# A change to a kernel

A Trainium2 kernel in raw Bass for eight cores. Each change is traced through the code before it is run; then its result is given, and at the end why.

## The inputs

From the reference program:

~~~python
D_MODEL = 1024
BATCH = 16
SEQ = 2048
DEPTH = 2
HEAD_DIM_A = 64
N_HEADS_A = 6
D_A = N_HEADS_A * HEAD_DIM_A
HEAD_DIM_B = 96
N_HEADS_B = 4
D_B = N_HEADS_B * HEAD_DIM_B
POOL_WINDOWS = (2, 4, 8, 16)
N_GROUPS_C = len(POOL_WINDOWS)
GROUP_DIM_C = 64
D_C = N_GROUPS_C * GROUP_DIM_C
D_MIX = D_A + D_B + D_C
D_IN = 2 * D_A + 2 * D_B + D_C
CONV_WIDTH = 31
CHUNK = 128
D_FF = ((8 * D_MODEL // 3 + 255) // 256) * 256
RMS_EPS = 1e-6
LN_EPS = 1e-5
kernel_name = "hybrid_conv_gmlp_pool_block"
def setup_inputs(seed: int = 0) -> dict:
    key = jax.random.key(seed)
    ks = jax.random.split(key, 20)
    n = lambda k, shape, s: jax.random.normal(k, shape, jnp.float32) * s
    L = DEPTH
    return {
        "x": n(ks[0], (BATCH, SEQ, D_MODEL), 1.0),
        "norm1_g": 1.0 + n(ks[1], (L, D_MODEL), 0.02),
        "w_in": n(ks[2], (L, D_MODEL, D_IN), D_MODEL ** -0.5),
        "conv_w": n(ks[3], (L, CONV_WIDTH, D_A), CONV_WIDTH ** -0.5),
        "conv_b": n(ks[4], (L, D_A), 0.01),
        "conv_ln_g": 1.0 + n(ks[5], (L, D_A), 0.02),
        "conv_ln_b": n(ks[6], (L, D_A), 0.01),
        "w_pw": n(ks[7], (L, D_A, D_A), D_A ** -0.5),
        "sg_ln_g": 1.0 + n(ks[8], (L, D_B), 0.02),
        "sg_ln_b": n(ks[9], (L, D_B), 0.01),
        "w_s": n(ks[10], (L, N_HEADS_B, CHUNK, CHUNK), CHUNK ** -0.5),
        "b_s": 1.0 + n(ks[11], (L, N_HEADS_B, CHUNK), 0.02),
        "w_pool": n(ks[12], (L, N_GROUPS_C, GROUP_DIM_C, GROUP_DIM_C), GROUP_DIM_C ** -0.5),
        "pool_scale": 1.0 + n(ks[13], (L, D_C), 0.02),
        "w_out": n(ks[14], (L, D_MIX, D_MODEL), D_MIX ** -0.5),
        "norm2_g": 1.0 + n(ks[15], (L, D_MODEL), 0.02),
        "w_gate_up": n(ks[16], (L, D_MODEL, 2 * D_FF), D_MODEL ** -0.5),
        "w_down": n(ks[17], (L, D_FF, D_MODEL), D_FF ** -0.5),
        "final_g": 1.0 + n(ks[18], (D_MODEL,), 0.02),
    }
~~~

## The kernel

This version passes the check below. Parts that the changes do not touch are left out, as marked.

~~~python
import numpy as np
import concourse.bass as bass
import concourse.mybir as mybir
from concourse.bass_utils import run_bass_kernel_spmd
F32 = mybir.dt.float32
BF16 = mybir.dt.bfloat16
AF = mybir.ActivationFunctionType
ALU = mybir.AluOpType
D = 1024
S = 2048
NT = 512
NJ = S // NT
NTC = S // 128
DA = 384
DB = 384
DC = 256
# ... lines 17 to 20 left out
CW = 31
ZH = 16
W = ZH + NT
NB = S // 32
NG = DA // 4
# ... lines 26 to 28 left out
CHUNKS = [(0, 6), (6, 6), (12, 6), (18, 4)]
LASTC = len(CHUNKS) - 1
# ... lines 31 to 37 left out
PV_G1, PV_G2, PV_LNG, PV_LNB, PV_PS, PV_SGG, PV_SGB, NPV = 0, 8, 16, 19, 22, 24, 27, 30
PIECES = [[(0, 64, 0), (64, 32, 0), (96, 32, 1)], [(0, 64, 1), (64, 64, 2)], [(0, 32, 2), (32, 32, 3), (64, 64, 3)]]
BSROWS = [(0, 0, 96, 0), (0, 96, 32, 1), (1, 0, 64, 1), (1, 64, 64, 2), (2, 0, 32, 2), (2, 32, 96, 3)]
class Count:
    def __init__(self, nc, name, values, step=1):
        self.sem = nc.alloc_semaphore(name)
        self.step = step
        self.n = 0
        self.known = bool(values.get("complete"))
        self.values = values.setdefault(name, {})
    def up(self, *event):
        self.n += self.step
        self.values[event] = self.n
        return self.sem
    def at(self, *event):
        return self.values[event] if self.known else self.values.get(event, self.step)
class Banks:
    def __init__(self, values, counts):
        self.known = bool(values.get("complete"))
        self.of = values.setdefault("bank_of", {})
# ... lines 58 to 66 left out
        self.of[group] = i
# ... lines 68 to 70 left out
        return i, self.counts[name].sem, self.counts[name].at("bank", *prev)
    def free(self, name, *group):
        self.freed[group] = name
        return self.counts[name].up("bank", *group)
    def __call__(self, *group):
        return self.of[group] if self.known else self.of.get(group, 0)
def build_pass(nseq, L, values):
    nc = bass.Bass("TRN2", target_bir_lowering=False)
    def din(name, shape):
        return nc.dram_tensor(name, list(shape), F32, kind="ExternalInput").ap()
    x_d = din("x", [nseq, S, D])
    norm1_g_d = din("norm1_g", [L, D])
    w_in_d = din("w_in", [L, D, DIN])
    conv_w_d = din("conv_w", [L, CW, DA])
    conv_b_d = din("conv_b", [L, DA])
    conv_ln_g_d = din("conv_ln_g", [L, DA])
    conv_ln_b_d = din("conv_ln_b", [L, DA])
    w_pw_d = din("w_pw", [L, DA, DA])
    sg_ln_g_d = din("sg_ln_g", [L, DB])
    sg_ln_b_d = din("sg_ln_b", [L, DB])
# ... lines 91 to 93 left out
    pool_scale_d = din("pool_scale", [L, DC])
    w_out_d = din("w_out", [L, D, D])
    norm2_g_d = din("norm2_g", [L, D])
# ... lines 97 to 101 left out
    ck_d = nc.dram_tensor("ck_scratch", [L, 128, 64 * NG], BF16).ap()
    top = nc.sbuf_top
    cur = [(nc.sbuf_base + 31) // 32 * 32]
    def alloc(name, shape, dt, at=None):
# ... lines 106 to 119 left out
    pv = alloc("pv", [128, L, 32], F32)
# ... lines 121 to 140 left out
    w_ag = alloc("w_ag", [128, 8, 768], BF16, rG())
# ... lines 142 to 180 left out
    cn = [alloc("cn%d" % i, [128, 4, DA], BF16, c) for i in range(2)]
# ... lines 182 to 187 left out
    ck = [alloc("ck0", [128, 64, NG], BF16, rA()), alloc("ck1", [128, 64, NG], BF16, rH(16384))]
    ckG = alloc("ckG", [128, 64, NG], BF16, rG())
# ... lines 190 to 192 left out
    band = alloc("band", [128, 96], BF16, c)
    wl4 = alloc("wl4", [128, L, NG], BF16, c)
    stg = [alloc("stg0", [128, 24, 2, 128], BF16, rD()), alloc("stg1", [128, 24, 2, 128], BF16, rR(12512))]
# ... lines 196 to 198 left out
    pvst = [alloc("pvst%d" % i, [32, 128], F32, c) for i in range(L)]
    wlF = alloc("wlF", [128, L, NG], F32, c)
    bank = [nc.alloc_psum_tensor("bank%d" % i, [128, 512], F32) for i in range(8)]
    bankb = [b[:].bitcast(BF16) for b in bank]
    pe_ = Count(nc, "pe", values)
    dv_ = Count(nc, "dve", values)
    ac_ = Count(nc, "act", values)
    gp_ = Count(nc, "pool", values)
    counts = {"pe": pe_, "dve": dv_, "act": ac_, "pool": gp_}
    BK = Banks(values, counts)
# ... lines 209 to 215 stand in the diff
    d_bs = Count(nc, "dma_bs", values, 16 * 6)
# ... lines 217 to 223 stand in the diff
    d_wo = Count(nc, "dma_wo", values, 16 * 3)
    d_p = [Count(nc, "dma_p%d" % i, values, 16 * (16 if i < NJ - 1 else 8)) for i in range(NJ)]
    d_ph = Count(nc, "dma_p_half", values, 16 * 8)
    d_ct = [Count(nc, "dma_ct%d" % i, values, 16 * 16) for i in range(NJ)]
    d_toe = [Count(nc, "dma_toe%d" % i, values, 16) for i in range(NTOE)]
    d_ring = [Count(nc, "dma_ring%d" % i, values, 32) for i in range(NRING)]
    d_wd = Count(nc, "dma_wd", values, 16)
    SL = [(s, l) for s in range(nseq) for l in range(L)]
    def prev_of(s, l):
        if l > 0:
            return (s, l - 1)
        return (s - 1, L - 1) if s > 0 else None
# ... lines 236 to 248 left out
    def conv_at(s, l, j, kind, i):
        table = CONV_AT_FIRST if s == 0 and l == 0 else CONV_AT
        return table.index((j, kind, i)) if (j, kind, i) in table else None
# ... lines 252 to 255 left out
    def pvc(l, i):
        return pv[:, l, i:i + 1]
    def y_pieces(e, j, parts, sem):
        for b in parts:
            for c4 in range(4):
# ... lines 261 to 266 stand in the diff
            if sem is not None:
                e.wait_ge(sem, v)
            return i
        def run(out, pairs):
            ins = None
            for n, (a, b) in enumerate(pairs):
                ins = e.matmul(out, a, b, start=(n == 0), stop=(n == len(pairs) - 1))
            return ins
        def norm_tr(tag, tc):
            i = group("T", tag, tc)
# ... lines 277 to 280 left out
            for k in range(8):
                ins = e.transpose(bankb[i][:, k * 128:(k + 1) * 128], hb_of(tag, tc)[:, k * 128:(k + 1) * 128], identb[:])
            ins.then_inc(pe_.up("T", tag, tc), 1)
        def ag(s, l, tc):
            j, q = tc // 4, tc % 4
# ... lines 286 to 293 stand in the diff
            i = group("ws", s, l)
            e.wait_ge(d_ws.sem, d_ws.at(s, l))
            for h in range(4):
                ins = e.transpose(bankb[i][:, h * 128:(h + 1) * 128], wsst[:, h, :], identb[:])
            ins.then_inc(pe_.up("ws", s, l), 1)
        def row_sums(s, l):
            i = group("rsum", s, l)
            e.wait_ge(gp_.sem, gp_.at("wsT", s, l))
            for c in range(3):
                for r0, n, h in PIECES[c]:
                    ins = e.matmul(bank[i][r0:r0 + n, c * 128:(c + 1) * 128], onesb[:, 0:n], wsT[:, h, :], start=True,
                                   stop=True)
            ins.then_inc(pe_.up("rsum", s, l), 1)
        def prep_w(s, l):
            e.wait_ge(d_wpw.sem, d_wpw.at(s, l))
            for o in range(3):
                i = group("pwT", s, l, o)
                for ic in range(3):
                    ins = e.transpose(bankb[i][:, ic * 128:(ic + 1) * 128], wpw[:, ic, o * 128:(o + 1) * 128], identb[:])
                ins.then_inc(pe_.up("pwT", s, l, o), 1)
            i = group("plT", s, l)
            e.wait_ge(d_wpl.sem, d_wpl.at(s, l))
            for m in range(2):
                ins = e.transpose(bankb[i][:, m * 128:(m + 1) * 128], wpl[:, m, :], identb[:])
            ins.then_inc(pe_.up("plT", s, l), 1)
        def fold_w(s, l):
            e.wait_ge(d_wo.sem, d_wo.at(s, l))
            e.wait_ge(ac_.sem, ac_.at("bank", "plT", s, l))
            for h in range(2):
                hc = slice(h * 512, (h + 1) * 512)
                for ic in range(3):
                    i = group("wa", s, l, h, ic)
# ... lines 326 to 330 left out
        def spatial(s, l, j):
            e.wait_ge(ac_.sem, ac_.at("vn", s, l, j, 3))
            for c in range(3):
                i = group("s", s, l, j, c)
                for q in range(4):
                    for r0, n, h in PIECES[c]:
                        ins = e.matmul(bank[i][r0:r0 + n, q * 128:(q + 1) * 128],
                                       vn[:, q, c * 128 + r0:c * 128 + r0 + n], wsT[:, h, :], start=True, stop=True)
                ins.then_inc(pe_.up("s", s, l, j, c), 1)
        def conv(s, l, n):
# ... lines 341 to 348 left out
            for half in range(2):
                sl = (2 * n + half) % NTOE
                e.wait_ge(d_toe[sl].sem, d_toe[sl].at(s, l, 2 * n + half))
                for g4 in range(4):
# ... lines 353 to 356 left out
                    ins = e.matmul(o, toe[sl][:, g4, 0, :], pbuf[:, 1:NB + 1, g], start=False, stop=True)
                if half == 0:
                    ins.then_inc(pe_.up("toe", s, l, 2 * n), 1)
            ins.then_inc(pe_.up("cv", s, l, n), 1)
# ... lines 361 to 388 left out
        def ya_tr(s, l, j):
            e.wait_ge(ac_.sem, ac_.at("cn", s, l, j, 3))
            for c in range(3):
                i = group("YA", s, l, j, c)
                for q in range(4):
                    ins = e.transpose(bankb[i][:, q * 128:(q + 1) * 128], cn[j % 2][:, q, c * 128:(c + 1) * 128],
                                      identb[:])
                ins.then_inc(pe_.up("YA", s, l, j, c), 1)
        def out_proj(s, l, tc):
# ... lines 398 to 402 left out
                    e.wait_ge(ac_.sem, ac_.at("bank", "wc", s, l, 1, 1))
            for h in range(2):
                i = group("wo", s, l, tc, h)
                for n, k in enumerate((3, 4, 5, 6, 7, 0, 1, 2)):
                    if n == 5 and q == 0 and h == 0:
                        e.wait_ge(ac_.sem, ac_.at("bank", "YA", s, l, j, 2))
                    ins = e.matmul(bank[i][:], hT[:, j, k, q * 128:(q + 1) * 128], w_out[:, k, h * 512:(h + 1) * 512],
                                   start=(n == 0), stop=(n == 7))
                ins.then_inc(pe_.up("wo", s, l, tc, h), 1)
        def gate_up(s, l, f, j):
            fp, half = f // 2, f % 2
            sl = fp % NRING
            fc = slice(half * 128, half * 128 + 128)
# ... lines 416 to 418 left out
                e.wait_ge(dv_.sem, dv_.at("bank", "T", (2, s, l), 4 * j + 3))
            for t, nm in enumerate(("gate", "up")):
                i = group(nm, s, l, f, j)
                run(bank[i][:], [(ring[sl][:, t, k, fc], hT[:, j, k, :]) for k in range(8)]).then_inc(
                    pe_.up(nm, s, l, f, j), 1)
        def down(s, l, ci, tc):
            f0, nf = CHUNKS[ci]
            tok = slice(tc * 128, (tc + 1) * 128)
            if tc == 0:
                e.wait_ge(d_wd.sem, d_wd.at(s, l, ci))
            if tc % 4 == 0:
                e.wait_ge(dv_.sem, dv_.at("bank", "up", s, l, f0 + nf - 1, tc // 4))
            for h in range(2):
# ... lines 432 to 454 stand in the diff
            lead = lead_of(s, l)
# ... lines 456 to 465 stand in the diff
                        prep_w(s, l)
            if not late_fold(s, l):
                fold_w(s, l)
# ... lines 469 to 473 left out
            for tc in range(NTC):
                out_proj(s, l, tc)
                if tc % 4 == 2 and tc + 2 < NTC:
# ... lines 477 to 480 left out
            for ci, (f0, nf) in enumerate(CHUNKS):
                if ci < LASTC:
# ... lines 483 to 490 left out
                    for tc in range(NTC):
                        down(s, l, ci, tc)
                else:
                    for j in range(NJ):
                        for f in range(f0, f0 + nf):
# ... lines 496 to 499 left out
                            if nx is not None and slot >= 16 - lead_of(*nx):
# ... lines 501 to 503 left out
    def vector_engine(e):
        def norm_put(tag, tc):
            j, q = tc // 4, tc % 4
            if tag == (1, 0, 0) and tc == 8:
                e.wait_ge(d_ck.sem, d_ck.at("out"))
# ... lines 509 to 514 left out
        def glu(s, l, tc):
            j, q = tc // 4, tc % 4
            if q == 0:
                if j >= 2:
                    e.wait_ge(d_p[j - 2].sem, d_p[j - 2].at(s, l))
                elif j == 0 and prev_of(s, l) is not None:
                    e.wait_ge(pe_.sem, pe_.at("dn", *prev_of(s, l), LASTC, NTC - 1, 1))
            e.wait_ge(ac_.sem, ac_.at("bank", "g", s, l, tc))
            e.wait_ge(pe_.sem, pe_.at("a", s, l, tc))
            e.tensor_tensor(out=yst[j % 2][:, q, :], in0=sg[tc % 2][:], in1=bank[BK("a", s, l, tc)][:, 0:DA],
                            op=ALU.mult).then_inc(BK.free("dve", "a", s, l, tc), 1)
        def ln_stats(buf, src, ready, done):
            for q in range(4):
                e.wait_ge(*ready(q))
                e.bn_stats(out=buf[:, q, 0:6], in_=src[:, q, :]).then_inc(dv_.up("bn", *done, q), 1)
# ... lines 530 to 537 left out
        def ln_v(s, l, j):
            if j > 0:
                e.wait_ge(ac_.sem, ac_.at("vn", s, l, j - 1, 3))
            elif prev_of(s, l) is not None:
                e.wait_ge(ac_.sem, ac_.at("vn", *prev_of(s, l), NJ - 1, 3))
            ln_stats(lnv, vg, lambda q: (ac_.sem, ac_.at("bank", "v", s, l, j, q)), ("lnv", s, l, j))
# ... lines 544 to 548 left out
        def gate_b(s, l, j):
            for c in range(3):
                e.wait_ge(pe_.sem, pe_.at("s", s, l, j, c))
                out = hT[:, j, 3 + c, :].rearrange("p (q t) -> p q t", t=128)
                e.scalar_tensor_tensor(out=out, in0=bank[BK("s", s, l, j, c)][:].rearrange("p (q t) -> p q t", t=128),
                                       scalar=pvc(l, PV_SGG + c),
                                       in1=bT[:, c, :].unsqueeze(1).broadcast_to([128, 4, 128]),
                                       op0=ALU.mult, op1=ALU.add).then_inc(BK.free("dve", "s", s, l, j, c), 1)
            e.wait_ge(ac_.sem, ac_.at("bank", "u", s, l, j, 2))
            for c in range(3):
                e.wait_ge(dv_.sem, dv_.at("bank", "s", s, l, j, c))
                e.tensor_tensor(out=hT[:, j, 3 + c, :], in0=hT[:, j, 3 + c, :], in1=ug[:, c, :], op=ALU.mult).then_inc(
                    dv_.up("yb", s, l, j, c), 1)
        def conv_put(s, l, n):
            if n is None:
# ... lines 564 to 569 stand in the diff
                up = BK.free("dve", "cv", s, l, n) if h == 1 else dv_.up("cvp", s, l, n)
                e.tensor_tensor(out=cst[h][:, :, 8 * n:8 * n + 8], in0=src[:, 32 * h:32 * h + 32, :],
                                in1=cbT[:, 8 * n:8 * n + 8].unsqueeze(1).broadcast_to([128, 32, 8]),
                                op=ALU.add).then_inc(up, 1)
        def pool_step(s, l, j, name, ins):
            ins.then_inc(dv_.up("pb", s, l, j, name), 1)
            e.wait_ge(dv_.sem, dv_.at("pb", s, l, j, name))
        def pool_sums(s, l, j):
            e.wait_ge(ac_.sem, ac_.at("bank", "z", s, l, j, 1))
# ... lines 579 to 607 left out
        def add_x(tc, h, *grp):
            e.wait_ge(pe_.sem, pe_.at(*grp))
            xs = x[:, tc, h * 512:(h + 1) * 512]
            e.tensor_tensor(out=xs, in0=xs, in1=bank[BK(*grp)][:], op=ALU.add).then_inc(BK.free("dve", *grp), 1)
# ... lines 612 to 620 left out
        e.memset(wlF[:], 0.0).then_inc(dv_.up("wl0"), 1)
        e.memset(stg[0][:].rearrange("p g s t -> p (g s t)").bitcast(F32), 0.0).then_inc(dv_.up("stg0"), 1)
        e.memset(mcol[0:64, :], 0.0).then_inc(dv_.up("mcol0"), 1)
# ... lines 624 to 660 stand in the diff
                            op0=ALU.min).then_inc(dv_.up("cnt", m), 1)
# ... lines 662 to 668 stand in the diff
            lead = lead_of(s, l)
# ... lines 670 to 683 stand in the diff
                if j == NJ - 1:
                    ln_a(s, l, 0)
                ln_v(s, l, j)
                if j == 0:
                    e.wait_ge(pe_.sem, pe_.at("rsum", s, l))
                    e.wait_ge(d_bs.sem, d_bs.at(s, l))
                    for c in range(3):
                        up = BK.free("dve", "rsum", s, l) if c == 2 else dv_.up("bTp", s, l, c)
                        e.scalar_tensor_tensor(out=bT[:, c, :], in0=bank[BK("rsum", s, l)][:, c * 128:(c + 1) * 128],
                                               scalar=pvc(l, PV_SGB + c), in1=bT[:, c, :], op0=ALU.mult,
# ... lines 694 to 706 left out
            for tc in range(NTC):
# ... lines 708 to 720 left out
                    e.wait_ge(ac_.sem, ac_.at("bank", "gate", s, l, f, j))
                    e.wait_ge(pe_.sem, pe_.at("up", s, l, f, j))
# ... lines 723 to 753 left out
    def scalar_engine(e):
# ... lines 755 to 768 left out
        def sq_first(s, tc):
            e.wait_ge(d_x[tc].sem, d_x[tc].at(s))
            square((1, s, 0), tc)
# ... lines 772 to 777 left out
        def last_square(s, l, tc):
            e.wait_ge(dv_.sem, dv_.at("bank", "dn", s, l, LASTC, tc, 1))
            square((1, s, l + 1) if l + 1 < L else (3, s, 0), tc)
        def sig(s, l, tc):
            e.wait_ge(pe_.sem, pe_.at("g", s, l, tc))
            if tc >= 2:
                e.wait_ge(dv_.sem, dv_.at("bank", "a", s, l, tc - 2))
            elif tc == 0:
                if prev_of(s, l) is not None:
                    e.wait_ge(pe_.sem, pe_.at("dn", *prev_of(s, l), LASTC, NTC - 1, 1))
            e.activation(out=sg[tc % 2][:], in_=bank[BK("g", s, l, tc)][:, 0:DA], func=AF.Sigmoid).then_inc(
                BK.free("act", "g", s, l, tc), 1)
        def prep_s(s, l):
            e.wait_ge(pe_.sem, pe_.at("ws", s, l))
            e.activation(out=wsT[:].rearrange("p h t -> p (h t)"), in_=bankb[BK("ws", s, l)][:, 0:512],
                         func=AF.Copy).then_inc(BK.free("act", "ws", s, l), 1)
        def prep_w(s, l):
            for o in range(3):
                e.wait_ge(pe_.sem, pe_.at("pwT", s, l, o))
                e.activation(out=wpwT[:, o, :], in_=bankb[BK("pwT", s, l, o)][:, 0:DA], func=AF.Copy).then_inc(
                    BK.free("act", "pwT", s, l, o), 1)
            e.wait_ge(pe_.sem, pe_.at("plT", s, l))
            for m in range(2):
                up = BK.free("act", "plT", s, l) if m == 1 else ac_.up("plTp", s, l)
                e.activation(out=wplT[:, m, :], in_=bankb[BK("plT", s, l)][:, m * 128:(m + 1) * 128], func=AF.Copy,
                             scale=pvc(l, PV_PS + m)).then_inc(up, 1)
        def fold_w(s, l):
            for h in range(2):
                hc = slice(h * 512, (h + 1) * 512)
                e.wait_ge(pe_.sem, pe_.at("wa", s, l, h, 2))
                for ic in range(3):
                    e.activation(out=w_out[:, ic, hc], in_=bank[BK("wa", s, l, h, ic)][:], func=AF.Copy).then_inc(
                        BK.free("act", "wa", s, l, h, ic), 1)
                for m in range(2):
                    e.wait_ge(pe_.sem, pe_.at("wc", s, l, h, m))
                    e.activation(out=w_out[:, 6 + m, hc], in_=bank[BK("wc", s, l, h, m)][:], func=AF.Copy).then_inc(
                        BK.free("act", "wc", s, l, h, m), 1)
        def uvz(s, l, j):
            if j > 0:
                e.wait_ge(ac_.sem, ac_.at("vn", s, l, j - 1, 3))
            elif s == 0 and l == 0:
                e.wait_ge(d_tw[0].sem, d_tw[0].at(2))
# ... lines 820 to 825 left out
            if j > 0:
                e.wait_ge(dv_.sem, dv_.at("yc", s, l, j - 1))
                e.activation(out=zc[:, :, 0:ZH], in_=zc[:, :, NT:NT + ZH], func=AF.Copy).then_inc(
# ... lines 829 to 832 left out
            for m in range(2):
                e.wait_ge(pe_.sem, pe_.at("z", s, l, j, m))
                e.activation(out=zc[:, m, ZH:W], in_=bank[BK("z", s, l, j, m)][:], func=AF.Copy).then_inc(
                    BK.free("act", "z", s, l, j, m), 1)
# ... lines 837 to 846 left out
            for c in range(3):
                e.wait_ge(pe_.sem, pe_.at("u", s, l, j, c))
                e.activation(out=ug[:, c, :], in_=bank[BK("u", s, l, j, c)][:], func=AF.Gelu).then_inc(
                    BK.free("act", "u", s, l, j, c), 1)
# ... lines 851 to 859 left out
        def ya_put(s, l, j):
            for c in range(3):
                e.wait_ge(pe_.sem, pe_.at("YA", s, l, j, c))
                e.activation(out=hT[:, j, c, :], in_=bankb[BK("YA", s, l, j, c)][:, 0:NT], func=AF.Silu,
                             scale=pvc(l, PV_LNG + c), bias=pvc(l, PV_LNB + c)).then_inc(
                    BK.free("act", "YA", s, l, j, c), 1)
        def expand(r):
# ... lines 867 to 873 stand in the diff
                e.wait_ge(d_tw[r % 2].sem, d_tw[r % 2].at(r - 2))
            e.activation(out=stg[r % 2][96:128, :, :, 96:128],
                         in_=ck[0][96:128, :, 24 * r:24 * r + 24].rearrange("p (s t) g -> p g s t", t=32),
                         func=AF.Copy).then_inc(ac_.up("xp", r), 1)
        def toe_write(r):
            e.wait_ge(dv_.sem, dv_.at("xp", r, 2))
            e.wait_ge(ac_.sem, ac_.at("xp", r))
            e.dma_start(out=toe_d[0, 6 * r:6 * r + 6].rearrange("n p c -> p n c"),
                        in_=stg[r % 2][:].rearrange("p (n g) s t -> p n (g s t)", g=4)).then_inc(
                d_tw[r % 2].up(r), 16)
        def expand_later(n):
            if n == 0:
                e.wait_ge(d_ck.sem, d_ck.at("in"))
                e.wait_ge(gp_.sem, gp_.at("stgC"))
            if n >= 3:
                e.wait_ge(d_tw1[n % 3].sem, d_tw1[n % 3].at(n - 3))
            for c4 in range(4):
                ps = slice(32 * c4, 32 * c4 + 32)
# ... lines 892 to 917 stand in the diff
                sig(s, l, tc)
                if l > 0 and tc == 0:
                    hb_act(t1, 15)
                if l == 0:
                    nt = tc + (6 if first else 7)
                    if nt < NTC:
# ... lines 924 to 933 stand in the diff
                        prep_w(s, l)
            if not late_fold(s, l):
                fold_w(s, l)
# ... lines 937 to 942 left out
            for tc in range(NTC):
                e.wait_ge(dv_.sem, dv_.at("bank", "wo", s, l, tc, 1))
# ... lines 945 to 949 left out
                if tc % 4 == 2 and tc + 2 < NTC:
# ... lines 951 to 955 left out
            for ci, (f0, nf) in enumerate(CHUNKS):
                order = [(f, j) for f in range(f0, f0 + nf) for j in range(NJ)]
                if ci == LASTC:
                    order = [(f, j) for j in range(NJ) for f in range(f0, f0 + nf)]
                for f, j in order:
                    e.wait_ge(pe_.sem, pe_.at("gate", s, l, f, j))
                    if n >= 2:
                        e.wait_ge(dv_.sem, dv_.at("bank", "up", s, l, *hist[n - 2]))
                    hist.append((f, j))
                    e.activation(out=tt_[n % 2][:], in_=bank[BK("gate", s, l, f, j)][:], func=AF.Silu).then_inc(
                        BK.free("act", "gate", s, l, f, j), 1)
# ... lines 967 to 969 left out
                    if ci == LASTC:
# ... lines 971 to 975 left out
                        if l + 1 == L and nx is not None and slot >= 9:
                            sq_first(s + 1, slot - 9)
                            if hb_on_act((1,) + nx, slot - 9):
                                hb_act((1,) + nx, slot - 9)
            for tc in range(12, NTC):
# ... lines 981 to 983 left out
    def gpsimd_engine(e):
# ... lines 985 to 999 left out
        def hb_scale(tag, tc):
# ... lines 1001 to 1005 left out
                e.wait_ge(pe_.sem, pe_.at("T", tag, tc - 2))
            e.tensor_scalar(out=hb_of(tag, tc)[:], in0=x[:, tc, :], scalar1=rsd[:, tag[0], tc:tc + 1], scalar2=None,
# ... lines 1008 to 1016 stand in the diff
                e.dma_start(out=w_uvz[:, :, c0:c1], in_=wv[:, :, 768 + c0:768 + c1]).then_inc(d_wuvz[b].up(s, l), 16)
        def load_ws(s, l):
            e.dma_start(out=wsst[:], in_=w_s_d[l].rearrange("h t s -> t h s")).then_inc(d_ws.up(s, l), 16)
        def load_pw(s, l):
            e.memset(wpl[:], 0.0).then_inc(gp_.up("wpl0", s, l), 1)
            e.dma_start(out=wpw[:], in_=w_pw_d[l].rearrange("(k p) c -> p k c", p=128)).then_inc(d_wpw.up(s, l), 16)
            e.wait_ge(gp_.sem, gp_.at("wpl0", s, l))
            d_wpl.up(s, l)
            for g in range(4):
                m, h = g // 2, g % 2
                e.dma_start(out=wpl[64 * h:64 * h + 64, m, 64 * h:64 * h + 64], in_=w_pool_d[l, g]).then_inc(
                    d_wpl.sem, 16)
        def y_half(s, l):
            e.wait_ge(dv_.sem, dv_.at("bank", "a", s, l, NTC - 1))
            d_ph.up(s, l)
            y_pieces(e, NJ - 1, (2, 3), d_ph.sem)
        def load_wout(s, l):
            d_wo.up(s, l)
            for k0, k1 in ((0, 3), (6, 8), (3, 6)):
                e.dma_start(out=w_out[:, k0:k1, :],
                            in_=w_out_d[l, k0 * 128:k1 * 128, :].rearrange("(k p) n -> p k n", p=128)).then_inc(
                    d_wo.sem, 16)
        def load_ring(s, l, fp):
            sl = fp % NRING
            wv = w_gu_d[l].rearrange("(k p) c -> p k c", p=128)
            d_ring[sl].up(s, l, fp)
            for t in range(2):
                e.dma_start(out=ring[sl][:, t], in_=wv[:, :, t * DFF + 256 * fp:t * DFF + 256 * fp + 256]).then_inc(
# ... lines 1045 to 1052 left out
        e.memset(band[:], 0.0).then_inc(gp_.up("band0"), 1)
# ... lines 1054 to 1058 left out
        e.memset(stg[1][:].rearrange("p g s t -> p (g s t)").bitcast(F32), 0.0).then_inc(gp_.up("stg1"), 1)
# ... lines 1060 to 1065 left out
        for s, l in SL:
            t1 = (1, s, l)
            pr = prev_of(s, l)
            if pr is None:
# ... lines 1070 to 1076 left out
                e.memset(pbuf[:, 0, :], 0.0).then_inc(gp_.up("pad", s, l), 1)
                for tc in range(4, 9):
                    hb_scale(t1, tc)
# ... lines 1080 to 1089 stand in the diff
                load_ws(s, l)
                load_wout(s, l)
                if l == 0:
                    for tc in range(7, NTC):
                        hb_scale(t1, tc)
                    e.wait_ge(pe_.sem, pe_.at("T", t1, NTC - 1))
                elif s == 0:
                    for i in range(3):
                        e.wait_ge(d_tw1[i].sem, d_tw1[i].at(21 + i))
                load_pw(s, l)
            e.wait_ge(ac_.sem, ac_.at("bank", "ws", s, l))
            if l == 0 and s > 0:
                for i in range(2):
                    e.wait_ge(d_out[i].sem, d_out[i].at(s - 1, NTC - 2 + i))
            e.memset(zc[:, :, 0:ZH], 0.0).then_inc(gp_.up("zhalo", s, l), 1)
# ... lines 1105 to 1110 stand in the diff
            ln_scale("lnv", lnv, s, l, 3)
            ln_scale("lna", lna, s, l, 1)
            e.wait_ge(d_ct[0].sem, d_ct[0].at(s, l))
# ... lines 1114 to 1119 left out
            for tc in range(NTC):
# ... lines 1121 to 1124 left out
            if nx is not None:
# ... lines 1126 to 1135 left out
            for ci, (f0, nf) in enumerate(CHUNKS):
                if ci < LASTC:
                    for fp in range(f0 // 2, (f0 + nf) // 2):
                        if fp + NRING < NFP:
                            e.wait_ge(pe_.sem, pe_.at("up", s, l, 2 * fp + 1, NJ - 1))
                            load_ring(s, l, fp + NRING)
                    e.wait_ge(pe_.sem, pe_.at("dn", s, l, ci, NTC - 1, 1))
# ... lines 1143 to 1146 left out
            if l + 1 < L:
                for tc in range(NTC):
                    hb_scale((1,) + nx, tc)
            else:
                for slot in range(4, 20):
                    rstd((3, s, 0), slot - 4)
                    if nx is not None and 9 <= slot < 16:
                        hb_scale((1,) + nx, slot - 9)
    def sync_engine(e):
        def x_load(s, tc):
# ... lines 1157 to 1166 stand in the diff
                d_toe[sl].up(s, l, n), 16)
        def y_move(s, l, j):
            e.wait_ge(dv_.sem, dv_.at("bank", "a", s, l, 4 * j + 3))
            d_p[j].up(s, l)
            y_pieces(e, j, (0, 1, 2, 3) if j < NJ - 1 else (0, 1), d_p[j].sem)
        def c_move(s, l, j):
            if j == 0:
                e.wait_ge(dv_.sem, dv_.at("bank", "cv", s, l, NCV - 1))
            if j == 1:
                e.wait_ge(ac_.sem, ac_.at("bank", "wc", s, l, 1, 1))
            if j >= 2:
                e.wait_ge(ac_.sem, ac_.at("cn", s, l, j - 2, 3))
            d_ct[j].up(s, l)
            for b in range(4):
                for c4 in range(4):
# ... lines 1182 to 1215 stand in the diff
            d_cb.up(s, l)
# ... lines 1217 to 1224 stand in the diff
            e.wait_ge(dv_.sem, dv_.at("bank", "a", s, l, NTC - 1))
            for n in range(NTOE):
                toe_load(s, l, n)
# ... lines 1228 to 1232 left out
            if l + 1 < L and s == 0:
                e.wait_ge(d_ct[2].sem, d_ct[2].at(s, l))
                e.wait_ge(d_ct[3].sem, d_ct[3].at(s, l))
                e.dma_start(out=ckG[:].rearrange("p i g -> p (i g)"), in_=ck_d[1]).then_inc(d_ck.up("in"), 16)
                for n in range(24):
                    e.wait_ge(ac_.sem, ac_.at("xp1", n, 3))
                    e.dma_start(out=toe_d[1, n], in_=stgC[n % 3][:].rearrange("p g s t -> p (g s t)")).then_inc(
                        d_tw1[n % 3].up(n), 16)
            if l + 1 == L:
                e.wait_ge(ac_.sem, ac_.at("cn", s, l, NJ - 1, 3))
                e.dma_start(out=gFB[:], in_=final_g_d.partition_broadcast(128)).then_inc(d_gf.up(s), 16)
                for tc in range(NTC):
# ... lines 1245 to 1247 left out
                    if s + 1 < nseq:
                        x_load(s + 1, tc)
        for i in range(2):
            e.wait_ge(d_out[i].sem, d_out[i].at(nseq - 1, NTC - 2 + i))
# ... lines 1252 to 1259 left out
    values = {}
# ... lines 1261 to 1285 left out
~~~

## The check

Each version is built for the chip and then run in the instruction-level simulator with its race detector on. The run must end, and the outputs must be finite and agree with the reference within bounds. A version can fail by a data race, a semaphore race, a deadlock, NaN or inf, wrong values, a read of memory that it has not written, or a refusal by the build. The simulator fills memory that was never written with NaN and refuses most reads of bytes that still belong to an earlier tile.

## Change 1, to the kernel above

~~~diff
--- before.py
+++ after.py
@@ -209,7 +209,7 @@
     d_x = [Count(nc, "dma_x%d" % i, values, 16) for i in range(NTC)]
     d_out = [Count(nc, "dma_out%d" % i, values, 16) for i in range(2)]
     d_par = [Count(nc, "dma_par%d" % l, values, 16 * 7) for l in range(L)]
-    d_wl = Count(nc, "dma_wl", values, 16 * 4)
+    d_wl = [Count(nc, "dma_wl%d" % i, values, 16 * 2) for i in range(2)]
     d_tw = [Count(nc, "dma_toewr%d" % i, values, 16) for i in range(2)]
     d_tw1 = [Count(nc, "dma_toewr1_%d" % i, values, 16) for i in range(3)]
     d_ck = Count(nc, "dma_ck", values, 16)
@@ -217,7 +217,7 @@
     d_cb = Count(nc, "dma_cb", values, 16 * 4)
     d_ws = Count(nc, "dma_ws", values, 16)
     d_gf = Count(nc, "dma_gf", values, 16)
-    d_wag = [Count(nc, "dma_wag%d" % i, values, 16) for i in range(2)]
+    d_wag = Count(nc, "dma_wag", values, 16)
     d_wuvz = [Count(nc, "dma_wuvz%d" % i, values, 16) for i in range(3)]
     d_wpw = Count(nc, "dma_wpw", values, 16)
     d_wpl = Count(nc, "dma_wpl", values, 16 * 4)
@@ -261,6 +261,19 @@
                 i0 = 1 + 16 * j + b
                 e.dma_start(out=pbuf[32 * c4:32 * c4 + 32, i0:i0 + 13:4, :],
                             in_=yst[j % 2][32 * b:32 * b + 32, :, c4 * NG:(c4 + 1) * NG]).then_inc(sem, 16)
+    def wl_load(e, i):
+        d_wl[i].up()
+        for c4 in (2 * i, 2 * i + 1):
+            e.dma_start(out=wlF[32 * c4:32 * c4 + CW, :, :],
+                        in_=conv_w_d[:, :, c4 * NG:(c4 + 1) * NG].rearrange("l k g -> k l g")).then_inc(d_wl[i].sem, 16)
+    def par_load(e, l):
+        d_par[l].up()
+        srcs = [(norm1_g_d[l], PV_G1, 8), (norm2_g_d[l], PV_G2, 8), (conv_ln_g_d[l], PV_LNG, 3),
+                (conv_ln_b_d[l], PV_LNB, 3), (pool_scale_d[l], PV_PS, 2), (sg_ln_g_d[l], PV_SGG, 3),
+                (sg_ln_b_d[l], PV_SGB, 3)]
+        for src, r0, nr in srcs:
+            e.dma_start(out=pvst[l][r0:r0 + nr, :], in_=src.rearrange("(r c) -> r c", c=128)).then_inc(
+                d_par[l].sem, 16)
     def tensor_engine(e):
         def group(*name):
             i, sem, v = BK.take(*name)
@@ -286,8 +299,8 @@
             e.wait_ge(dv_.sem, dv_.at("bank", "T", (1, s, l), tc))
             for h, nm in enumerate(("a", "g")):
                 i = group(nm, s, l, tc)
-                if tc == 0:
-                    e.wait_ge(d_wag[h].sem, d_wag[h].at(s, l))
+                if tc == 0 and h == 0:
+                    e.wait_ge(d_wag.sem, d_wag.at(s, l))
                 run(bank[i][:, 0:DA], [(hT[:, j, k, q * 128:(q + 1) * 128], w_ag[:, k, h * DA:(h + 1) * DA])
                                        for k in range(8)]).then_inc(pe_.up(nm, s, l, tc), 1)
         def prep_s(s, l):
@@ -432,23 +445,24 @@
                 i = group("dn", s, l, ci, tc, h)
                 run(bank[i][:], [(act[:, fi, tok], wd[:, fi, h * 512:(h + 1) * 512]) for fi in range(nf)]).then_inc(
                     pe_.up("dn", s, l, ci, tc, h), 1)
-        e.wait_ge(dv_.sem, dv_.at("band"))
-        e.wait_ge(d_wl.sem, d_wl.at())
-        for l in range(L):
-            for n in range(13):
-                i = group("ck", l, n)
-                for idx in range(5 * n, min(5 * n + 5, 64)):
-                    o = 63 - idx % 32 - 32 * (idx // 32)
-                    for c4 in range(4):
-                        ps = slice(32 * c4, 32 * c4 + 32)
-                        ins = e.matmul(bank[i][ps, (idx - 5 * n) * NG:(idx - 5 * n + 1) * NG], band[ps, o:o + 32],
-                                       wl4[ps, l, :], start=True, stop=True)
-                ins.then_inc(pe_.up("ck", l, n), 1)
-        for l in range(L):
+        def taps(l, n):
+            i = group("ck", l, n)
+            for idx in range(5 * n, min(5 * n + 5, 64)):
+                o = 63 - idx % 32 - 32 * (idx // 32)
+                for c4 in range(4):
+                    ps = slice(32 * c4, 32 * c4 + 32)
+                    ins = e.matmul(bank[i][ps, (idx - 5 * n) * NG:(idx - 5 * n + 1) * NG], band[ps, o:o + 32],
+                                   wl4[ps, l, :], start=True, stop=True)
+            ins.then_inc(pe_.up("ck", l, n), 1)
+        def pv_tr(l):
             i = group("pv", l)
             e.wait_ge(d_par[l].sem, d_par[l].at())
             e.wait_ge(gp_.sem, gp_.at("identF"))
             e.transpose(bank[i][:, 0:NPV], pvst[l][0:NPV, :], identF[0:NPV, 0:NPV]).then_inc(pe_.up("pv", l), 1)
+        e.wait_ge(dv_.sem, dv_.at("band"))
+        for n in range(13):
+            taps(0, n)
+        pv_tr(0)
         for s, l in SL:
             t1 = (1, s, l)
             first = s == 0 and l == 0
@@ -456,10 +470,20 @@
             if first:
                 for tc in range(4):
                     norm_tr(t1, tc)
+                    if tc == 1:
+                        for n in range(3):
+                            taps(1, n)
+                for n in range(3, 7):
+                    taps(1, n)
             for tc in range(NTC):
                 ag(s, l, tc)
                 if tc + lead < NTC:
                     norm_tr(t1, tc + lead)
+                if first and tc < 2:
+                    for n in range(7 + 3 * tc, 10 + 3 * tc):
+                        taps(1, n)
+                if first and tc == 6:
+                    pv_tr(1)
                 if tc == 14:
                     prep_s(s, l)
                     if not late_fold(s, l):
@@ -564,6 +588,8 @@
                 return
             if n == 0:
                 e.wait_ge(d_cb.sem, d_cb.at(s, l))
+                if s == 0 and l == 0:
+                    e.wait_ge(d_tw[1].sem, d_tw[1].at(3))
             e.wait_ge(pe_.sem, pe_.at("cv", s, l, n))
             src = bank[BK("cv", s, l, n)][:].rearrange("p (g b) -> p b g", b=NB)
             for h in range(2):
@@ -624,37 +650,35 @@
         e.memset(mcol[64:128, :], 1.0).then_inc(dv_.up("mcol1"), 1)
         for m, p0, w in ((0, 0, 2.0), (0, 64, 4.0), (1, 0, 8.0), (1, 64, 16.0)):
             e.memset(wcol[p0:p0 + 64, m:m + 1], w).then_inc(dv_.up("wcol", m, p0), 1)
-        e.wait_ge(d_wl.sem, d_wl.at())
+        for i in range(2):
+            e.wait_ge(d_wl[i].sem, d_wl[i].at())
         e.tensor_copy(out=wl4[:], in_=wlF[:]).then_inc(dv_.up("wl4"), 1)
         e.wait_ge(gp_.sem, gp_.at("identF"))
         e.wait_ge(gp_.sem, gp_.at("band0"))
         for c4 in range(4):
             ps = slice(32 * c4, 32 * c4 + 32)
             e.tensor_copy(out=band[ps, 33:65], in_=identF[ps, 32 * c4:32 * c4 + 32]).then_inc(dv_.up("band"), 1)
-        for l in range(L):
-            for n in range(0, 13, 2):
-                w = min(5, 64 - 5 * n)
-                e.wait_ge(pe_.sem, pe_.at("ck", l, n))
-                e.tensor_copy(out=ck[l][:, 5 * n:5 * n + w, :].rearrange("p i g -> p (i g)"),
-                              in_=bank[BK("ck", l, n)][:, 0:w * NG]).then_inc(BK.free("dve", "ck", l, n), 1)
-        def expand(r):
-            if r == 0:
-                e.wait_ge(dv_.sem, dv_.at("bank", "ck", 0, 12))
-                e.wait_ge(ac_.sem, ac_.at("bank", "ck", 0, 11))
-            elif r == 1:
-                e.wait_ge(gp_.sem, gp_.at("stg1"))
-            elif r >= 2:
-                e.wait_ge(d_tw[r % 2].sem, d_tw[r % 2].at(r - 2))
-            for c4 in range(3):
-                ps = slice(32 * c4, 32 * c4 + 32)
-                e.tensor_copy(out=stg[r % 2][ps, :, :, 32 * c4:32 * c4 + 32],
-                              in_=ck[0][ps, :, 24 * r:24 * r + 24].rearrange("p (s t) g -> p g s t", t=32)).then_inc(
-                    dv_.up("xp", r, c4), 1)
-        expand(0)
-        expand(1)
-        for l in range(L):
+        def taps_put(l, n):
+            w = min(5, 64 - 5 * n)
+            e.wait_ge(pe_.sem, pe_.at("ck", l, n))
+            e.tensor_copy(out=ck[l][:, 5 * n:5 * n + w, :].rearrange("p i g -> p (i g)"),
+                          in_=bank[BK("ck", l, n)][:, 0:w * NG]).then_inc(BK.free("dve", "ck", l, n), 1)
+        def pv_put(l):
             e.wait_ge(pe_.sem, pe_.at("pv", l))
             e.tensor_copy(out=pv[:, l, 0:NPV], in_=bank[BK("pv", l)][:, 0:NPV]).then_inc(BK.free("dve", "pv", l), 1)
+        def expand(r, c4):
+            if c4 == 0 and r == 1:
+                e.wait_ge(gp_.sem, gp_.at("stg1"))
+            elif c4 == 0 and r >= 2:
+                e.wait_ge(d_tw[r % 2].sem, d_tw[r % 2].at(r - 2))
+            ps = slice(32 * c4, 32 * c4 + 32)
+            e.tensor_copy(out=stg[r % 2][ps, :, :, 32 * c4:32 * c4 + 32],
+                          in_=ck[0][ps, :, 24 * r:24 * r + 24].rearrange("p (s t) g -> p g s t", t=32)).then_inc(
+                dv_.up("xp", r, c4), 1)
+        for n in range(13):
+            taps_put(0, n)
+        pv_put(0)
+        e.wait_ge(dv_.sem, dv_.at("bank", "pv", 0))
         e.wait_ge(gp_.sem, gp_.at("iota"))
         for m in range(2):
             e.tensor_scalar(out=invc[:, m, :], in0=invc[:, m, :], scalar1=wcol[:, m:m + 1], scalar2=None,
@@ -662,7 +686,6 @@
         e.wait_ge(dv_.sem, dv_.at("cnt", 1))
         e.reciprocal(out=invc[:], in_=invc[:]).then_inc(dv_.up("invc"), 1)
         e.reciprocal(out=wcol[:], in_=wcol[:]).then_inc(dv_.up("wcol"), 1)
-        e.wait_ge(dv_.sem, dv_.at("bank", "pv", L - 1))
         for s, l in SL:
             t1 = (1, s, l)
             first = s == 0 and l == 0
@@ -670,14 +693,23 @@
             if first:
                 for tc in range(4):
                     norm_put(t1, tc)
+                    if tc in (1, 3):
+                        taps_put(1, 2 * tc - 2)
+                        taps_put(1, 2 * tc)
             for tc in range(NTC):
                 glu(s, l, tc)
                 if l == 0 and s > 0 and tc < 4:
                     final(s - 1, 12 + tc)
                 if tc + lead < NTC:
                     norm_put(t1, tc + lead)
-                if first and tc in (9, 11):
-                    expand(2 if tc == 9 else 3)
+                if first and tc < 2:
+                    for n in ((8,), (10, 12))[tc]:
+                        taps_put(1, n)
+                if first and tc < 13 and tc != 6:
+                    n = tc if tc < 6 else tc - 1
+                    expand(n // 3, n % 3)
+                if first and tc == 6:
+                    pv_put(1)
             for j in range(NJ):
                 for q in range(4):
                     conv_put(s, l, conv_at(s, l, j, "v", q))
@@ -867,7 +899,6 @@
             if r == 0:
                 e.wait_ge(dv_.sem, dv_.at("stg0"))
                 e.wait_ge(dv_.sem, dv_.at("bank", "ck", 0, 12))
-                e.wait_ge(ac_.sem, ac_.at("bank", "ck", 0, 11))
             elif r == 1:
                 e.wait_ge(gp_.sem, gp_.at("stg1"))
             elif r >= 2:
@@ -892,26 +923,27 @@
                 e.activation(out=stgC[n % 3][ps, :, :, 32 * c4:32 * c4 + 32],
                              in_=ckG[ps, :, 4 * n:4 * n + 4].rearrange("p (s t) g -> p g s t", t=32),
                              func=AF.Copy).then_inc(ac_.up("xp1", n, c4), 1)
-        for l in range(L):
-            for n in range(1, 13, 2):
-                w = min(5, 64 - 5 * n)
-                e.wait_ge(pe_.sem, pe_.at("ck", l, n))
-                e.activation(out=ck[l][:, 5 * n:5 * n + w, :].rearrange("p i g -> p (i g)"),
-                             in_=bank[BK("ck", l, n)][:, 0:w * NG], func=AF.Copy).then_inc(
-                    BK.free("act", "ck", l, n), 1)
+        def taps_put(n):
+            e.wait_ge(pe_.sem, pe_.at("ck", 1, n))
+            e.activation(out=ck[1][:, 5 * n:5 * n + 5, :].rearrange("p i g -> p (i g)"),
+                         in_=bank[BK("ck", 1, n)][:, 0:5 * NG], func=AF.Copy).then_inc(BK.free("act", "ck", 1, n), 1)
+        e.wait_ge(dv_.sem, dv_.at("wl0"))
+        wl_load(e, 1)
+        par_load(e, 0)
         for s, l in SL:
             t1 = (1, s, l)
             first = s == 0 and l == 0
             if first:
-                expand(0)
-                expand(1)
-                for tc in range(4):
-                    sq_first(s, tc)
+                sq_first(s, 0)
+                sq_first(s, 1)
                 hb_act(t1, 1)
-                toe_write(0)
+                sq_first(s, 2)
+                sq_first(s, 3)
                 hb_act(t1, 3)
-                toe_write(1)
+                taps_put(1)
                 sq_first(s, 4)
+                taps_put(3)
+                taps_put(5)
                 sq_first(s, 5)
                 hb_act(t1, 5)
             for tc in range(NTC):
@@ -924,10 +956,13 @@
                         sq_first(s, nt)
                         if hb_on_act(t1, nt):
                             hb_act(t1, nt)
-                if first and tc in (9, 11):
-                    expand(2 if tc == 9 else 3)
-                if first and tc in (10, 12):
-                    toe_write(2 if tc == 10 else 3)
+                if first and tc < 2:
+                    for n in ((7, 9), (11,))[tc]:
+                        taps_put(n)
+                if first and tc in (2, 5, 9, 12):
+                    expand((2, 5, 9, 12).index(tc))
+                if first and tc in (3, 6, 10, 13):
+                    toe_write((3, 6, 10, 13).index(tc))
                 if tc == 14:
                     prep_s(s, l)
                     if not late_fold(s, l):
@@ -1008,9 +1043,7 @@
                             op0=ALU.mult).then_inc(gp_.up("hb", tag, tc), 1)
         def load_win_ag(s, l):
             wv = w_in_d[l].rearrange("(k p) c -> p k c", p=128)
-            for h in range(2):
-                e.dma_start(out=w_ag[:, :, h * DA:(h + 1) * DA], in_=wv[:, :, h * DA:(h + 1) * DA]).then_inc(
-                    d_wag[h].up(s, l), 16)
+            e.dma_start(out=w_ag[:], in_=wv[:, :, 0:2 * DA]).then_inc(d_wag.up(s, l), 16)
         def load_win_uvz(s, l):
             wv = w_in_d[l].rearrange("(k p) c -> p k c", p=128)
             for b, (c0, c1) in enumerate(((384, 768), (768, 1024), (0, 384))):
@@ -1080,10 +1113,6 @@
                 load_win_uvz(s, l)
                 for tc in range(9, NTC):
                     hb_scale(t1, tc)
-                e.wait_ge(dv_.sem, dv_.at("xp", 3, 2))
-                e.wait_ge(ac_.sem, ac_.at("xp", 3))
-                load_wout(s, l)
-                load_pw(s, l)
             else:
                 e.wait_ge(pe_.sem, pe_.at("dn", *pr, LASTC, NTC - 1, 1))
                 e.memset(pbuf[:, 0, :], 0.0).then_inc(gp_.up("pad", s, l), 1)
@@ -1105,6 +1134,10 @@
             e.affine_select(out=wsT[:], in_=wsT[:], pattern=[[0, 4], [1, 128]], compare_op=ALU.is_ge, fill=0.0, base=0,
                             channel_multiplier=-1).then_inc(gp_.up("wsT", s, l), 1)
             y_half(s, l)
+            if pr is None:
+                e.wait_ge(ac_.sem, ac_.at("xp", 3))
+                load_pw(s, l)
+                load_wout(s, l)
             for j in range(3):
                 ln_scale("lnv", lnv, s, l, j)
             ln_scale("lna", lna, s, l, 0)
@@ -1157,10 +1190,11 @@
             e.dma_start(out=x[:, tc, :], in_=x_d[s, tc * 128:(tc + 1) * 128, :]).then_inc(d_x[tc].up(s), 16)
         def toe_load(s, l, n):
             sl = n % NTOE
-            if n == 0 and s == 0:
-                for i in range(2) if l == 0 else range(3):
-                    tw = d_tw[i] if l == 0 else d_tw1[i]
-                    e.wait_ge(tw.sem, tw.at(2 + i if l == 0 else 21 + i))
+            if s == 0 and l == 0 and n % 6 == 0:
+                e.wait_ge(d_tw[n // 6 % 2].sem, d_tw[n // 6 % 2].at(n // 6))
+            if s == 0 and l > 0 and n == 0:
+                for i in range(3):
+                    e.wait_ge(d_tw1[i].sem, d_tw1[i].at(21 + i))
             if n >= NTOE:
                 e.wait_ge(pe_.sem, pe_.at("toe", s, l, n - NTOE))
             e.dma_start(out=toe[sl][:].rearrange("p g s t -> p (g s t)"), in_=toe_d[l, n]).then_inc(
@@ -1182,34 +1216,7 @@
                     i0 = 16 * (j % 2) + b
                     e.dma_start(out=ctk[j % 2][32 * b:32 * b + 32, :, c4 * NG:(c4 + 1) * NG],
                                 in_=cst[j // 2][32 * c4:32 * c4 + 32, i0:i0 + 13:4, :]).then_inc(d_ct[j].sem, 16)
-        def par_load(l):
-            d_par[l].up()
-            srcs = [(norm1_g_d[l], PV_G1, 8), (norm2_g_d[l], PV_G2, 8), (conv_ln_g_d[l], PV_LNG, 3),
-                    (conv_ln_b_d[l], PV_LNB, 3), (pool_scale_d[l], PV_PS, 2), (sg_ln_g_d[l], PV_SGG, 3),
-                    (sg_ln_b_d[l], PV_SGB, 3)]
-            for src, r0, nr in srcs:
-                e.dma_start(out=pvst[l][r0:r0 + nr, :], in_=src.rearrange("(r c) -> r c", c=128)).then_inc(
-                    d_par[l].sem, 16)
-        e.wait_ge(dv_.sem, dv_.at("wl0"))
-        d_wl.up()
-        for c4 in range(4):
-            e.dma_start(out=wlF[32 * c4:32 * c4 + CW, :, :],
-                        in_=conv_w_d[:, :, c4 * NG:(c4 + 1) * NG].rearrange("l k g -> k l g")).then_inc(d_wl.sem, 16)
-        for tc in range(4):
-            x_load(0, tc)
-        for l in range(L):
-            par_load(l)
-        for tc in range(4, 8):
-            x_load(0, tc)
-        e.wait_ge(dv_.sem, dv_.at("bank", "ck", 1, 12))
-        e.wait_ge(ac_.sem, ac_.at("bank", "ck", 1, 11))
-        e.dma_start(out=ck_d[1], in_=ck[1][:].rearrange("p i g -> p (i g)")).then_inc(d_ck.up("out"), 16)
-        for tc in range(8, NTC):
-            x_load(0, tc)
-        for s, l in SL:
-            pr = prev_of(s, l)
-            if pr is not None:
-                e.wait_ge(pe_.sem, pe_.at("dn", *pr, LASTC, NTC - 1, 1))
+        def b_load(s, l):
             d_bs.up(s, l)
             for c, r0, n, h in BSROWS:
                 e.dma_start(out=bT[r0:r0 + n, c, :], in_=b_s_d[l, h].partition_broadcast(n)).then_inc(d_bs.sem, 16)
@@ -1217,8 +1224,25 @@
             for c4 in range(4):
                 e.dma_start(out=cbT[32 * c4:32 * c4 + 32, :],
                             in_=conv_b_d[l, c4 * NG:(c4 + 1) * NG].partition_broadcast(32)).then_inc(d_cb.sem, 16)
+        e.wait_ge(dv_.sem, dv_.at("wl0"))
+        wl_load(e, 0)
+        for tc in range(12):
+            x_load(0, tc)
+        e.wait_ge(dv_.sem, dv_.at("bank", "ck", 1, 12))
+        e.wait_ge(ac_.sem, ac_.at("bank", "ck", 1, 11))
+        e.dma_start(out=ck_d[1], in_=ck[1][:].rearrange("p i g -> p (i g)")).then_inc(d_ck.up("out"), 16)
+        for tc in range(12, NTC):
+            x_load(0, tc)
+        par_load(e, 1)
+        for s, l in SL:
+            pr = prev_of(s, l)
+            if pr is not None:
+                e.wait_ge(pe_.sem, pe_.at("dn", *pr, LASTC, NTC - 1, 1))
+                b_load(s, l)
             y_move(s, l, 0)
             y_move(s, l, 1)
+            if pr is None:
+                b_load(s, l)
             y_move(s, l, 2)
             if l == 0 and s > 0:
                 e.wait_ge(pe_.sem, pe_.at("T", (1, s, l), NTC - 1))
~~~

### Trace

1. Hunks in order.
- `d_wl` becomes two counts of step 32, and `d_wag` becomes one count of step 16.
- `wl_load(e, i)` and `par_load(e, l)` become shared helpers over wlF and pvst.
- `ag` waits `d_wag` once.
- PE: `taps(l, n)` and `pv_tr(l)`. Layer 1's 13 tap groups and its pv transpose move into the first block.
- `conv_put` gains a wait on `d_tw[1].at(3)`.
- DVE: all of ck[0], ck[1]'s even groups, `pv_put`, and `expand(r, c4)` spread over tc 0..12 (stg, ck[0]).
- ACT: ck[1]'s odd groups, half of wlF, par 0, and expand/toe_write at tc 2..13.
- Pool: one w_ag DMA; load_pw/load_wout go after `y_half`.
- Sync: `toe_load` waits in four steps, and the x, par and b loads are reordered.

2. wlF. Does PE lose the wait that covered wl4? Each `wl_load` issues two DMAs of 16, so its semaphore reaches 32 = step, and no other increment uses it. DVE waits both, copies wl4, then copies band. PE's `dv_.at("band")` resolves to the fourth band increment, a DVE count above wl4's. Both writers of wlF wait `wl0`. Covered.

3. w_ag. `wv[:, :, 0:2 * DA]` is 768 columns and w_ag is [128, 8, 768]. The cast DMA stays on GpSimd, where the Trainium skill requires it. One increment of 16 per (s, l) is met by the h == 0 wait before both "a" and "g".

4. pv. par 0 is seven DMAs on ACT and par 1 seven on sync, each to 112 = 16 * 7. `pv_tr(0)` waits `d_par[0]`, DVE copies and waits `("bank", "pv", 0)`, and norm_put follows. Was the removed wait for pv 1 needed? `pv_put(1)` runs at tc 6 of the first block. Later DVE waits on its own count, such as `("bank", "s", 0, 0, j, c)` in gate_b, lie above it, and ACT's `("bank", "a", ..)` waits from later tiles do as well. Layer 1 reads pv only after those.

5. PSUM order. The body of `take` is left out; an eight-bank rotation is taken as a trial. PE's order is ck0 0..12 (0–12), pv0 13, T0 14, T1 15, ck1 0–2 (16–18), T2 19, T3 20, ck1 3–6 (21–24), a0 25, g0 26, T4 27, ck1 7–9 (28–30), a1 31, g1 32, T5 33, ck1 10–12 (34–36).
- a0 needs ck1 1 freed: ACT does that after hb 3, which needs no transpose.
- ck1 8 needs ck1 3, which ACT frees after sq 4.
- T5 needs a0: glu 0 needs sig 0, which follows hb 5.
- ck1 12 needs ck1 7, freed by ACT at tc 0.

No backward edge appears. DVE frees 0, 2, 4, 6, 8, 10, 12 and ACT frees 1, 3, 5, 7, 9, 11, so every layer-1 group has exactly one reader.

6. ck[1] sits at H + 16384, and hT has 8192 bytes per j, so it covers j = 2 and part of j = 3. The first norm write there is tc 8, and norm_put still waits `d_ck.at("out")`. Sync issues that DMA after twelve x loads and the waits for ck1 12 (DVE tc 1) and ck1 11 (ACT tc 1). By ACT tc 1 the squares reach nt = 7, so x 8..11 suffice in hand. x 12 is first needed at ACT tc 6. No cycle.

7. expand. DVE: tc 0–2 is r 0, 3–5 is r 1, 7–9 is r 2, 10–12 is r 3. Is ck[0] complete before r 0? The pv 0 wait lies above all thirteen DVE tap copies, and ACT waits ck 0 12. r 2 at DVE tc 7 waits `d_tw[0].at(0)`, issued by ACT at tc 3 after DVE tc 2. r 3 at tc 10 waits the write from ACT tc 6. ACT tc 10 waits DVE tc 9, and ACT tc 13 waits DVE tc 12, whose sig 12 is already past. Per semaphore the second write follows the first's completion, so 16 then 32 has no mixing.

8. toe_d. Loads n = 0, 6, 12, 18 wait r = 0, 1, 2, 3, and write r holds n 6r..6r+5. Each DRAM read is ordered by a full 16-count.

9. The old n = 0 wait also ordered whatever overlays stg[1]. Two cst tiles of the indexed span [128, 32, 96 or fewer] are a likely tenant, and the new `conv_put` wait orders them. stg[0]'s tenants meet uvz's `d_tw[0].at(2)`. toe's allocation is left out; an overlap with stg cannot be excluded from the print.

10. Pool. The moved loads formerly waited both `xp 3`. Now `y_half` waits DVE's a 15, which follows xp 3 2 of tc 12, and the ACT half is waited explicitly. Can this hang? PE's `prep_w` sits at tc 14 under `if not late_fold(s, l)`. Were late_fold false for (0, 0), PE would wait `d_wpw` before ag(15), while Pool waits for a 15: a cycle. late_fold's body is left out. The old order, with w_out loaded only after expand 3 and separate first-block conv tables, fits late folding for that block. Under it, prep_w and fold_w come after the ag loop, and Pool has nothing pending on them before the loads.

11. `b_load` for the first block runs after y_move 1. Its users wait `d_bs` (96) and `d_cb` (64), and y_move 1 needs only glu 7. In later blocks it keeps its dn wait.

12. Correction to step 7: stg[1] also needs its memset. `expand(1, 0)` waits `stg1` on DVE and ACT's expand(1) does as well; stg[0]'s memset precedes on DVE's count and is waited by ACT.

13. Weighing. Every printed access has an ordering line. The riskiest new access is cst's write over stg[1] once toe_load stops waiting for everything; `e.wait_ge(d_tw[1].sem, d_tw[1].at(3))` closes it. What remains is the unseen late_fold (a hang) and toe's placement (a race). The forecast is a pass, with a hang as the main alternative.

Verdict before the run: it passes the check (chance of passing: 73 in 100).

### Result

The version passed the check. It also gave the right result on a Trainium2 chip.

## Why change 1 passed

A near version failed with a data race:

~~~text
RaceCondition: Single-core race (core 0)
WRITE(c_lo_61) without proper synchronization with prior op READ(stg1_113) that updates dma_toewr1 to 32, but this WRITE only waited on dma_toewr1 >= 16. The prior op is SDMA packets on HWDGE queue of Activation (qActDynamicHW) engines 0,1,2,3,4,5,6,7,8,9,10,11,12,13,14,15 (#12 on engine 0).
Prior Instruction I-22007 : ACT DMACopy out=[dt.bfloat16@toe_scratch_set+2359296:[[1024, 128], [131072, 6], [1, 1024]]] in=[dt.bfloat16@stg1_113_set:[[6144, 128], [1024, 6], [1, 1024]]] queue=qActDynamicHW mode=Copy oob_is_err=True cce_op=AluOpType.bypass single_packet=False ant_dge_precooked=True  update:S[dma_toewr1]+=16
[cut]
~~~

From that version to this one:

~~~diff
--- before.py
+++ after.py
@@ -589,4 +589,6 @@
             if n == 0:
                 e.wait_ge(d_cb.sem, d_cb.at(s, l))
+                if s == 0 and l == 0:
+                    e.wait_ge(d_tw[1].sem, d_tw[1].at(3))
             e.wait_ge(pe_.sem, pe_.at("cv", s, l, n))
             src = bank[BK("cv", s, l, n)][:].rearrange("p (g b) -> p b g", b=NB)
~~~

The easiest place to break was the reuse of `stg[1]` by the first conv results. `toe_write(3)` is an ACT-queue DMA that reads `stg[1]`; `d_tw[1]` reaches 16 after r = 1 and 32 after r = 3. Before this change `toe_load` at n = 0 waited both full counts, so every conv bank, and the `conv_put` that copies it, came after that read.

The change waits per group of six: n = 6 takes `d_tw[1].at(1)`, which is 16, and only n = 18 takes `d_tw[1].at(3)`, which is 32. Conv group 0 needs only loads 0 and 1, so `conv_put` can reach its store with 16 as the only known count. DVE's own `expand(3, 0)` also waits only 16.

The added `e.wait_ge(d_tw[1].sem, d_tw[1].at(3))` holds DVE before the store. Without it the near version failed: the message gives WRITE(c_lo_61) against READ(stg1_113) by I-22007, which updates the semaphore to 32, while the write waited for 16. c_lo is likely `cst[0]`; its allocation is left out.

The message names the count that this write had to wait for, 32. The DMA page of the Trainium skill states that only a DMA's full semaphore increment means that all its data has landed, and 16 on `d_tw[1]` is the full count of r = 1 alone.

The trace in hindsight. The forecast was right. Step 9 decided it: it saw that the old n = 0 wait also ordered the tenants of `stg[1]`, and named the new `conv_put` wait as what orders `cst`. The near version's message supports that overlay, which the trace could only call likely.

Step 5 rested on an assumed eight-bank rotation, step 9 on unprinted placements of `cst` and toe, step 10 on the unprinted late_fold. The pass settles step 10's possible hang, and the detector reported no race from toe's placement. Step 13 kept both doubts open.

To carry over. When one wait for all of a buffer's DMA reads is split into later, finer waits, look for tiles that reuse the buffer's memory and check that each first write to it still waits for the last read's full count.
